# A change to a kernel

A Trainium2 kernel in Tile. Each change is traced through the code before it is run; then its result is given, and at the end why.

## The inputs

From the reference program:

~~~python
D_MODEL = 1024
BATCH = 1
SEQ = 256
DEPTH = 2
CHUNK = 64
Q_BLOCK = 128
NORM_EPS = 1e-6
NEG_INF = -1e30
N_EVEN = (DEPTH + 1) // 2
N_ODD = DEPTH // 2
RWKV_HEAD_DIM = 64
RWKV_WIDTH = D_MODEL // 2
RWKV_HEADS = RWKV_WIDTH // RWKV_HEAD_DIM
DECAY_LORA = 64
ICLR_LORA = 64
GATE_LORA = 160
RWKV_GN_EPS = 1e-5 * RWKV_HEAD_DIM
RWKV_SPLITS = (RWKV_WIDTH, 2 * RWKV_WIDTH, 3 * RWKV_WIDTH,
               3 * RWKV_WIDTH + DECAY_LORA, 3 * RWKV_WIDTH + DECAY_LORA + ICLR_LORA)
RWKV_COLS = 3 * RWKV_WIDTH + DECAY_LORA + ICLR_LORA + GATE_LORA
S5_WIDTH = D_MODEL - RWKV_WIDTH
S5_GROUP = 16
S5_GROUPS = S5_WIDTH // S5_GROUP
S5_STATE = 64
S5_DT_MIN = 1e-3
S5_DT_MAX = 1e-1
IN_COLS = RWKV_COLS + S5_WIDTH
MIX_WIDTH = RWKV_WIDTH + S5_WIDTH
DIFF_HEAD_DIM = 64
DIFF_V_DIM = 2 * DIFF_HEAD_DIM
DIFF_HEADS = D_MODEL // DIFF_V_DIM
DIFF_WIDTH = DIFF_HEADS * DIFF_V_DIM
MEM_LEN = 256
MEM_HEADS = 4
MEM_HEAD_DIM = D_MODEL // MEM_HEADS
D_FF = 2816
N_EXPERTS = 8
TOP_K = 2
def setup_inputs(seed=0):
    out = dict(first_inputs(seed))
    for name, value in second_inputs(seed + 1).items():
        if name != "x":
            out[name + "_2"] = value
    return out
def setup_inputs(seed=0):
    import zlib
    import numpy as np
    out = dict(_drawn_inputs(seed))
    spreads = {}
    factors = {'norm_xattn': 4.273,
     'norm_mem': 4.042,
     'xa_q_gain': 4.222,
     'xa_k_gain': 3.902,
     'rw_k_k': 8.0,
     's5_lam_re': 64.0,
     's5_b_glu': 2.932,
     'da_lam_q1': 4.105,
     'norm1_g_2': 5.443,
     'q_norm_g_2': 48.912,
     'k_norm_g_2': 44.296,
     'sg_norm_g_2': 64.0,
     'norm2_g_2': 21.605,
     'moe_b_router': 4.763,
     'sg_b_2': 8.0}
    for name, (base, spread) in spreads.items():
        noise = np.random.default_rng([zlib.crc32(name.encode()), seed]).standard_normal(out[name].shape)
        drawn = base * np.exp(spread * noise) if base else spread * noise
        out[name] = jnp.asarray(drawn.astype(out[name].dtype))
    for name, factor in factors.items():
        out[name] = (out[name] * factor).astype(out[name].dtype)
    return out
~~~

## The kernel

This version passes the check below. Parts that the changes do not touch are left out, as marked.

~~~python
import math
from contextlib import ExitStack
import numpy as np
import concourse.bass as bass
import concourse.tile as tile
from concourse import mybir
from concourse.masks import make_identity
F32 = mybir.dt.float32
F32R = mybir.dt.float32r
I32 = mybir.dt.int32
U32 = mybir.dt.uint32
AF = mybir.ActivationFunctionType
ALU = mybir.AluOpType
AX = mybir.AxisListType.X
PSUM = bass.MemoryType.PSUM
EPS = 1e-6
NEG = -1e30
PHASES = ["mix0", "xa0", "ff0", "mix1", "xa1", "ff1", "b0", "bf0", "b1", "bf1"]
JB = 2
LX = 2
LD = 3
LB = 3
LM = 3
SD = 2
RQ = 9
RQ2 = 4
SC = 0
# ... lines 28 to 33 stand in the diff
NE = 6
NP = 2
NR = 1
NM = 1
ZN = 2
EI = 2
SE = 2
SG = 1
WBUF = (6, 6, 1024)
BUFS = {"mix0": (3, 2, 1024)}
ZB = ["WA", "G0", "k0", "r0", "v0", "k1", "r1", "v1", "u0", "u1", "u2", "u3", "k2", "r2", "v2", "k3", "r3", "v3", "G1", "Z"]
def s_tiles(blocks):
    a = np.stack(blocks).reshape(len(blocks) // 2, 2, 8, 128, 128)
    return np.ascontiguousarray(a.transpose(0, 3, 1, 2, 4)).reshape(-1, 128, 2048)
def m_tiles(w):
    n = w.shape[1] // 512
    k = w.shape[0] // 512
    a = w.reshape(k, 4, 128, n, 512).transpose(3, 0, 2, 1, 4)
    return np.ascontiguousarray(a).reshape(n * k, 128, 2048)
def d_tiles(w):
    a = w.reshape(-1, 2, 128, 1024).transpose(0, 2, 1, 3)
    return np.ascontiguousarray(a).reshape(-1, 128, 2048)
def col_blocks(w):
    return [w[:, i:i + 128] for i in range(0, w.shape[1], 128)]
def tok(a):
    return np.ascontiguousarray(a.reshape(2, 128, -1).transpose(1, 0, 2))
def layout(I, phases):
    A = {}
    cols, off = [], {}
    def col(name, v):
        v = np.asarray(v, np.float32).reshape(-1, 128).T
        off[name] = (sum(c.shape[1] for c in cols), v.shape[1])
        cols.append(v)
    def dup(v):
        return np.concatenate([v, v])
    A["x"] = tok(I["x"][0])
    A["mem"] = tok(I["mem"][0])
    for l in range(2):
        for n in ("norm_mix", "norm_xattn", "norm_mem", "norm_ffn"):
            col(n + str(l), I[n][l])
        for n in ("xa_q_gain", "xa_k_gain"):
            col(n + str(l), I[n][l])
    for l in range(2):
        A["w_kv%d" % l] = m_tiles(I["xa_w_kv"][l])
        A["w_q%d" % l] = m_tiles(I["xa_w_q"][l])
# ... lines 79 to 174 left out
def build(tc, dram, off, out, phases):
    nc = tc.nc
    ctx = ExitStack()
    cp = ctx.enter_context(tc.tile_pool(name="cp", bufs=1))
# ... lines 179 to 181 left out
    pp = ctx.enter_context(tc.tile_pool(name="pp", bufs=1, space=PSUM))
# ... lines 183 to 208 left out
    np_ = ctx.enter_context(tc.tile_pool(name="np", bufs=1, side="right", reuse_waits="tile"))
# ... lines 210 to 236 left out
    def drive(*gens, bg=iter(()), slow=iter(()), every=1):
        nonlocal rounds
        gens = list(gens)
        while gens:
            for g in list(gens):
                try:
                    next(g)
                except StopIteration:
                    gens.remove(g)
            rounds += 1
            if rounds % every == 0:
                next(slow, None)
            if pace is None:
                next(bg, None)
            else:
                with tc.issue_after(pace.ins):
                    next(bg, None)
    def every(g, n):
        while True:
            for _ in range(n):
                next(g, None)
# ... lines 258 to 264 left out
    def idle(n):
        for _ in range(n):
            yield
    def chain(*fns):
        for f in fns:
            yield from f
    def mm3(ps, ah, al, bh, bl, st, sp):
        T.matmul(ps, ah, bh, start=st, stop=False)
        T.matmul(ps, ah, bl, start=False, stop=False)
        T.matmul(ps, al, bh, start=False, stop=sp)
# ... lines 275 to 311 left out
    def norm_new(gain, tag="C", xp=None):
        p = xp or np_
# ... lines 314 to 327 left out
        ps = psA((128, 4, 128), tag)
# ... lines 329 to 351 left out
    def norm_end(nm):
        hi, lo, ss, gain, tag = nm[:5]
        n = 1024 // (junk_at or (ap, 512))[1]
        while n > 1:
# ... lines 356 to 363 left out
    def norm_T(x, gain, tag="C", xp=None):
# ... lines 365 to 368 left out
        nm = norm_new(gain, tag, xp)
# ... lines 370 to 376 left out
        ps = psC((128, 2, 128))
# ... lines 378 to 383 left out
    def proj_M(xh, xl, name, c, tag=None):
        ps = [psA(tag=tag) for _ in range(2)]
        for j in range(2):
            w = wt(name, 2 * c + j)
            for kk in range(4):
                k = 4 * j + kk
                for t in range(2):
                    ts = slice(t * 128, t * 128 + 128)
                    mm3(ps[t], xh[:, k, ts], xl[:, k, ts], *w(kk * 512, 512), k == 0, k == 7)
                yield
        return ps
    def run(g):
        while True:
            try:
                next(g)
            except StopIteration as e:
                return e.value
    def down_acc(y, xh, xl, name, i, first, last):
        w = wt(name, i)
        for kk in range(2):
            k = 2 * i + kk
            for n in range(2):
                for t in range(2):
                    ts = slice(t * 128, t * 128 + 128)
                    mm3(y[t][n], xh(k)[:, ts], xl(k)[:, ts], *w(kk * 1024 + n * 512, 512),
                        k == 2 * first, k == 2 * last + 1)
    def down_last(y, xh, xl, name, tiles):
        nonlocal ready
        w = [wt(name, j) for j in tiles]
        nm = norm_new(nxt) if nxt else None
        tr = []
        for g, (n, t) in enumerate(((0, 0), (0, 1), (1, 0), (1, 1))):
            s = slice(n * 512, n * 512 + 512)
            ts = slice(t * 128, t * 128 + 128)
            with tc.issue_after(tr[g - 2].ins) if nm and g >= 2 else ExitStack():
                for j, wj in zip(tiles, w):
                    for kk in range(2):
                        k = 2 * j + kk
                        mm3(y[t][n], xh(k)[:, ts], xl(k)[:, ts], *wj(kk * 1024 + n * 512, 512), False, k == 2 * tiles[-1] + 1)
            V.tensor_tensor(h[:, t, s], y[t][n], h[:, t, s], op=ALU.add)
            if nm:
                tr.append(norm_part(nm, ht, n, t))
            else:
                nc.sync.dma_start(out[t * 128:t * 128 + 128, s], h[:, t, s])
        if nm:
            ready = norm_end(nm)
    def out_proj(xh, xl, name, last=2, order=(0, 1, 2, 3)):
        y = [[psA(tag=g) for _ in range(2)] for g in "AD"]
# ... lines 432 to 439 stand in the diff
            m = [m2[:, t] for t in range(2)]
        for t in range(2):
            nc.sync.dma_start(m[t], dram("mem")[:, t])
        xh, xl, rm = norm_T(m, "norm_mem%d" % l, tag, xp)
# ... lines 444 to 452 stand in the diff
                for a in range(2):
                    s = slice(a * 256, a * 256 + 256)
                    V.tensor_scalar(kn[t][:, s], kn[t][:, s], ks[t][:, a:a + 1], None, op0=ALU.mult)
                pt = psC((128, 4, 128))
                for b in range(4):
                    T.transpose(pt[:, b], kn[t][:, b * 128:(b + 1) * 128], ident)
                for b in range(2):
# ... lines 460 to 466 stand in the diff
                for kk in range(4):
                    k = 4 * j + kk
                    for t in range(2):
                        ts = slice(t * 128, t * 128 + 128)
                        wh, wl = w(kk * 512, 512)
                        mm3(ps[t], xh[:, k, ts], xl[:, k, ts], wh, wl, k == 0, k == 7)
                    yield
                if pend:
                    heads_T(*pend)
                    pend = None
# ... lines 477 to 482 stand in the diff
                S.copy(kn[t], ps[t])
# ... lines 484 to 493 stand in the diff
            if st is None:
                j = ap.tile([128, 512], F32, tag="junk", name="hj", bufs=JB)
            else:
                j = st.tile([128, 256], F32, tag="junk", name="hj", bufs=JB if st is ap else 1)
            if nh <= 2:
                for a in range(nh):
                    jj = j if st is not None else j[:, a * d:(a + 1) * d]
                    x = src[t][:, a * d:(a + 1) * d]
                    S.activation(jj, x, AF.Square, accum_out=ss[:, t, a:a + 1])
            else:
                S.activation(j[:, :nh * d], src[t][:, :nh * d], AF.Square)
# ... lines 505 to 517 stand in the diff
            rq = head_norm([q[:, t] for t in range(2)], rm, 2, 256)
            qT = ap.tile([128, 4, 256], F32, tag="qT", name="qT", bufs=2)
            for b2 in range(2):
                pt = psC((128, 2, 2, 128))
                for a in range(2):
                    for t in range(2):
                        b = 2 * b2 + a
                        T.transpose(pt[:, a, t], q[:, t, b * 128:(b + 1) * 128], ident)
                S.copy(qT[:, 2 * b2:2 * b2 + 2].rearrange("p a t -> p (a t)"), pt.rearrange("p a t c -> p (a t c)"))
            yield
            pT = ap.tile([128, 2, 2, 256], F32, tag="pT", name="pT", bufs=2)
            for t in range(2):
                sc = psB((128, 2, 256))
                for a in range(2):
                    for d in range(2):
                        T.matmul(sc[:, a], qT[:, 2 * a + d, t * 128:(t + 1) * 128], kT[:, 4 * c + 2 * a + d],
                                 start=d == 0, stop=d == 1)
                nm = ap.tile([128, 2], F32, tag="nm", name="nm", bufs=2)
                V.tensor_reduce(nm, sc, axis=AX, op=ALU.max, negate=True)
                nb = ap.tile([128, 2], F32, tag="nb", name="nb", bufs=2)
                V.tensor_tensor(nb, nm, rq[t], op=ALU.mult)
                p = ap.tile([128, 2, 256], F32, tag="p", name="p", bufs=2)
                sm = ap.tile([128, 2], F32, tag="sm", name="sm", bufs=2)
                for a in range(2):
                    S.activation(p[:, a], sc[:, a], AF.Exp, bias=nb[:, a:a + 1], scale=rq[t][:, a:a + 1],
                                 accum_out=sm[:, a:a + 1])
                rc = ap.tile([128, 2], F32, tag="rc", name="rc", bufs=2)
                V.reciprocal(rc, sm)
                for a in range(2):
                    V.tensor_scalar(p[:, a], p[:, a], rc[:, a:a + 1], None, op0=ALU.mult)
                yield
                pt = psC((128, 2, 2, 128))
                for a in range(2):
                    for m in range(2):
# ... lines 552 to 557 stand in the diff
                    b = 2 * b2 + a
                    for m in range(2):
                        T.matmul(po[:, a], v[:, m, c * 512 + b * 128:c * 512 + (b + 1) * 128], pT[:, b // 2, m],
                                 start=m == 0, stop=m == 1)
                s = slice(4 * c + 2 * b2, 4 * c + 2 * b2 + 2)
# ... lines 563 to 569 stand in the diff
        xh, xl, rm = norm_T(ht, "norm_mix1")
        dist = ap.tile([128, 384], F32, name="dist")
        S.dma_start(dist, dram("dist"))
        dr = ap.tile([128, 384], F32R, name="dr")
        G.tensor_scalar(dr, dist, 1.0, None, op0=ALU.mult)
        si = ap.tile([128, 8, 128], F32R, name="si")
        for i in range(8):
            G.tensor_scalar(si[:, i], ident, 2.0 ** -(i + 1), None, op0=ALU.mult)
        ones = ap.tile([128, 128], F32, name="ones")
        G.memset(ones, 1.0)
        lp = ap.tile([128, 2], F32, name="lp")
        V.tensor_tensor(lp[:, 0:1], col("lam_q1"), col("lam_k1"), op=ALU.mult)
        V.tensor_tensor(lp[:, 1:2], col("lam_q2"), col("lam_k2"), op=ALU.mult)
        pl = psC()
        T.matmul(pl[:, :2], ones, lp, start=True, stop=True)
        le = ap.tile([128, 2], F32, name="le")
        S.activation(le, pl[:, :2], AF.Exp)
        nlam = ap.tile([128, 1], F32, name="nlam")
        V.tensor_tensor(nlam, le[:, 1:2], le[:, 0:1], op=ALU.subtract)
        V.tensor_scalar(nlam, nlam, -linit, None, op0=ALU.add)
        gk = ap.tile([128, 1], F32, name="dgk")
        V.scalar_tensor_tensor(gk, col("da_q_gain"), 0.125, col("da_k_gain"), op0=ALU.mult, op1=ALU.mult)
        gs = ap.tile([128, 1], F32, name="dgs")
        V.tensor_scalar(gs, col("da_sub_gain"), 1.0 - linit, None, op0=ALU.mult)
        oh = ap.tile([128, 8, 256], F32R, name="oTh")
        ol = ap.tile([128, 8, 256], F32R, name="oTl")
        def qk(c, scale):
            ps = yield from proj_M(xh, xl, "w_qkv", c, tags[0])
            qn = ap.tile([128, 2, 512], F32, tag="qn", name="qn", bufs=2)
            for t in range(2):
                S.copy(qn[:, t], ps[t])
            rq = head_norm([qn[:, t] for t in range(2)], rm, 8, 64)
            for t in range(2):
                q3 = qn[:, t].rearrange("p (a b) -> p a b", a=8)
                V.tensor_tensor(q3, q3, rq[t][:, :, None].to_broadcast([128, 8, 64]), op=ALU.mult)
            yield
            qT = ap.tile([128, 4, 256], F32, tag="dqT" if scale is None else "dkT", name="dqT", bufs=2)
            for b2 in range(2):
                pt = psC((128, 2, 2, 128))
                for a in range(2):
                    for t in range(2):
                        b = 2 * b2 + a
# ... lines 612 to 619 left out
        def qkv(c):
            qT = yield from qk(c, None)
            kT = yield from qk(2 + c, gk)
            ps = yield from proj_M(xh, xl, "w_qkv", 4 + c, tags[0])
# ... lines 624 to 626 left out
            qkvs[c] = (qT, kT, v)
        def attn(c):
            qT, kT, v = qkvs[c]
            po = [psA((128, 4, 128), "A") for _ in range(2)]
            for i2 in range(2):
                pts = [psC((128, 3, 128)) for _ in range(2)]
                for t in range(2):
                    n = 128 * (t + 1)
                    sc = [psB((128, 2, 256)) for _ in range(2)]
                    for x in range(2):
# ... lines 637 to 639 left out
                        for a in range(2):
                            g = slice(64 * a, 64 * a + 64)
                            pm = T.matmul(sc[a][:, x, :n], qT[g, i, t * 128:t * 128 + 128], kT[g, i, :n],
# ... lines 643 to 658 left out
                    yield pm
                    for x in range(2):
                        for m in range(t + 1):
                            pm = T.transpose(pts[x][:, t + m], p[:, 0, x, m * 128:(m + 1) * 128], ident)
                    yield pm
                for x in range(2):
                    i = 2 * i2 + x
                    at = ap.tile([128, 3, 128], F32, tag="at", name="at", bufs=2)
                    S.copy(at, pts[x])
                    hs = slice(i * 128, i * 128 + 128)
                    T.matmul(po[0][:, i], at[:, 0], v[:, 0, hs], start=True, stop=True)
                    T.matmul(po[1][:, i], at[:, 1], v[:, 0, hs], start=True, stop=False)
                    pm = T.matmul(po[1][:, i], at[:, 2], v[:, 1, hs], start=False, stop=True)
                yield pm
            ss = ap.tile([128, 2, 4], F32, tag="oss", name="oss", bufs=2)
            ons = []
            for t in range(2):
                on = ap.tile([128, 4, 128], F32, tag="qn", name="on", bufs=2)
                S.copy(on, po[t])
                j = ap.tile([128, 512], F32, tag="junk", name="hj", bufs=JB)
                S.activation(j, on.rearrange("p a b -> p (a b)"), AF.Square)
                V.tensor_reduce(ss[:, t], j.rearrange("p (a b) -> p a b", a=4), axis=AX, op=ALU.add)
                ons.append(on)
            ro2 = rms_of(ss.rearrange("p t n -> p (t n)"), 8, 128, EPS)
            yield None
            for t in range(2):
                on, ro = ons[t], ro2[:, 4 * t:4 * t + 4]
                V.tensor_tensor(on, on, ro[:, :, None].to_broadcast([128, 4, 128]), op=ALU.mult)
                pt = psC((128, 4, 128))
                for i in range(4):
                    pm = T.transpose(pt[:, i], on[:, i], ident)
                split(oh[:, 4 * c:4 * c + 4, t * 128:(t + 1) * 128], ol[:, 4 * c:4 * c + 4, t * 128:(t + 1) * 128],
                      pt, gs)
                yield pm
        def paced(g):
            nonlocal pace
            for pm in g:
                pace = None
                yield
        tags, qkvs = [None], {}
        for _ in qkv(0):
# ... lines 700 to 706 stand in the diff
        drive(paced(attn(0)), bg=every(bg, R0))
        drive(bg)
        pace = None
        drive(paced(attn(1)), bg=every(kv, R1))
        drive(kv)
        pace = None
        out_proj(oh, ol, "w_dao", LD)
    def conv3(ps, l, name, b):
        o = ap.tile([128, 256], F32, tag=name, name=name, bufs=4)
        w = [col("%s%d_%d" % (name, l, i), b) for i in range(3)]
        S.activation(o, ps, AF.Copy, scale=w[1])
        V.scalar_tensor_tensor(o[:, 1:], ps[:, :255], w[0], o[:, 1:], op0=ALU.mult, op1=ALU.add)
        V.scalar_tensor_tensor(o[:, :255], ps[:, 1:], w[2], o[:, :255], op0=ALU.mult, op1=ALU.add)
        return o
    def block2(l):
        wn = "w_in%d" % l
        xh, xl, rm = norm_T(ht, "norm1_%d" % l)
        rope = ap.tile([128, 2, 2, 64], F32, name="rope")
        S.dma_start(rope.rearrange("p a b c -> p (a b c)"), dram("rope").rearrange("p a b -> p (a b)"))
        rows = ap.tile([128, 512], F32, name="rows")
        S.dma_start(rows, dram("rows%d" % l))
        sgw = ap.tile([128, 4, 128], F32, name="sgw")
        S.dma_start(sgw.rearrange("p a b -> p (a b)"), dram("sgw%d" % l))
        cg = ap.tile([128, 2, 2, 64], F32, name="cg")
        sg = ap.tile([128, 2, 2, 64], F32, name="sg")
        G.tensor_scalar(rows[:, :128], rows[:, :128], 0.125, None, op0=ALU.mult)
        for i in range(2):
            gr = rows[:, i * 128:i * 128 + 64]
            gw = rows[:, i * 128 + 64:i * 128 + 128]
            G.tensor_tensor(cg[:, i], rope[:, :, 0], gr[:, None, :].to_broadcast([128, 2, 64]), op=ALU.mult)
            G.tensor_tensor(sg[:, i], rope[:, :, 1], gw[:, None, :].to_broadcast([128, 2, 64]), op=ALU.mult)
        mh = ap.tile([128, 8, 256], F32R, name="oTh")
        ml = ap.tile([128, 8, 256], F32R, name="oTl")
        def rotate(out, ps, i, t, n):
            x = ps.rearrange("p (n a f c) -> p n a f c", n=n, a=2, f=2)
            c = cg[:, i, t][:, None, :].to_broadcast([128, n, 64])
            s = sg[:, i, t].rearrange("p (a f c) -> p a f c", a=2, f=2)
            sw = ap.tile([128, n, 2, 2, 16], F32, tag="sw%d" % n, name="sw", bufs=2)
            for f in range(2):
                V.tensor_tensor(sw[:, :, :, f], x[:, :, :, 1 - f],
                                s[:, None, :, f].to_broadcast([128, n, 2, 16]), op=ALU.mult)
            V.tensor_tensor(out, ps.rearrange("p (n c) -> p n c", n=n), c, op=ALU.mult)
            V.tensor_tensor(out, out, sw.rearrange("p n a f c -> p n (a f c)"), op=ALU.add)
        psq = run(proj_M(xh, xl, wn, 0))
# ... lines 751 to 757 left out
        psk = run(proj_M(xh, xl, wn, 1))
# ... lines 759 to 780 left out
        kT = ap.tile([128, 2, 256], F32, name="bkT")
        def attn():
# ... lines 783 to 786 left out
            S.copy(kT.rearrange("p g t -> p (g t)"), pt.rearrange("p g t c -> p (g t c)"))
            yield
            def soft(g, t):
                sc = [psB((128, 2, 256)) if t == 0 else psA((128, 2, 256), "D") for _ in range(2)]
                for b in range(2):
                    for x in range(2):
                        r = slice(64 * x, 64 * x + 64)
                        T.matmul(sc[x][:, b], qT[r, 2 * g + b, t * 128:t * 128 + 128], kT[r, g], start=True, stop=True)
# ... lines 795 to 831 left out
            for u in [(g, t) for g in range(2) for t in range(2)] + [None, None]:
# ... lines 833 to 835 left out
                if len(pend) > 1 or not u and pend:
                    e = pend.pop(0)
                    yield from turn(*e)
# ... lines 839 to 841 left out
        def rest():
            pss = yield from proj_M(xh, xl, wn, 2, "A")
# ... lines 844 to 852 left out
            psx = yield from proj_M(xh, xl, wn, 3, "A")
# ... lines 854 to 861 left out
                    T.matmul(pg[:, t, i], sgw[:, i], vn[:, t, i * 64:(i + 1) * 64], start=True, stop=True)
            for t in range(2):
                V.tensor_tensor(go[:, t].rearrange("p (a b) -> p a b", a=4), pg[:, t],
                                colr("sg_b%d" % l)[:, :, None].to_broadcast([128, 4, 64]), op=ALU.add)
                V.tensor_tensor(go[:, t], go[:, t], su[:, t], op=ALU.mult)
            yield
            pt = psC((128, 2, 2, 128))
            for b in range(2):
                for t in range(2):
                    T.transpose(pt[:, b, t], go[:, t, b * 128:(b + 1) * 128], ident)
            split(mh[:, 4:6].rearrange("p a t -> p (a t)"), ml[:, 4:6].rearrange("p a t -> p (a t)"),
                  pt.rearrange("p a t c -> p (a t c)"))
            yield
            for b in range(2):
                pt = psC((128, 2, 2, 128))
                for t in range(2):
                    T.transpose(pt[:, 0, t], cx[:, t, b * 128:(b + 1) * 128], ident)
                    T.transpose(pt[:, 1, t], cb[:, t, b * 128:(b + 1) * 128], ident)
                o = conv3(pt[:, 0].rearrange("p t c -> p (t c)"), l, "conv", b)
                V.tensor_tensor(o, o, pt[:, 1].rearrange("p t c -> p (t c)"), op=ALU.mult)
                split(mh[:, 6 + b], ml[:, 6 + b], o)
                yield
        f = rest()
        drive(attn(), bg=every(f, RB))
        drive(f)
        out_proj(mh, ml, "w_out%d" % l, LB, (2, 3, 0, 1))
    def mix0():
        nonlocal junk_at
        with tc.tile_pool(name="z", bufs=1, reuse_waits="tile") as zp:
            rrow = zp.tile([128, 256], F32, name="rrow")
            yab = zp.tile([128, 8, 256], F32, tag="yab", name="yab", bufs=1)
            uT = zp.tile([128, 4, 256], F32, name="uT")
            def zpair(i):
                w = wt("w_z", i)
                for b in range(2):
                    n = ZB[2 * i + b]
                    if n == "Z":
                        continue
                    ps = psA((128, 256), "A")
                    for k in range(8):
                        mm3(ps, *w((b * 8 + k) * 128, 128), xh[:, k], xl[:, k], k == 0, k == 7)
                        if k == 3:
# ... lines 904 to 910 stand in the diff
                xh, xl, rm = norm_T(ht, "norm_mix0", xp=zxp)
                bcast_row(rm, zp, rrow)
                with tc.tile_pool(name="s5prep", bufs=1, reuse_waits="tile") as sp:
                    s5c = s5_prep(zp, sp)
                def s5():
                    zx.close()
                    sp = s5x.enter_context(tc.tile_pool(name="s5", bufs=1, side="right", reuse_waits="tile"))
                    yield from s5_table(sp, s5c)
                    yield from s5_main(sp, s5c, yab, uT)
                rwkv(rp, zpair, yab, uT, rrow, s5())
                s5x.close()
            with tc.tile_pool(name="mo", bufs=1, reuse_waits="tile") as sp:
                junk_at = (sp, 512)
                s5_glu(sp, s5c, yab)
                mh = sp.tile([128, 8, 256], F32R, name="mh")
                ml = sp.tile([128, 8, 256], F32R, name="ml")
                for k in range(8):
                    split(mh[:, k], ml[:, k], yab[:, k])
                out_proj(mh, ml, "w_hyo", LM)
                junk_at = None
    def rwkv(rp, zpair, ya, uT, rrow, s5g):
        def load(name, n, rows=128):
            t = rp.tile([rows, n], F32, name=name)
            S.dma_start(t, dram(name))
            return t
        rwc = load("rwc", 962)
        wau, gu0, gu1 = load("wau", 512), load("gu0", 512), load("gu1", 512, 32)
        mAR, lm, eye = rwc[:, :128], rwc[:, 128:512], rwc[:, 512:576]
        smask, hsel, hblk = rwc[:, 576:832], rwc[:, 832:834], rwc[:, 834:962]
        om = rp.tile([128, 15], F32, name="om")
        V.tensor_scalar(om, colr("mu"), -1.0, 1.0, op0=ALU.mult, op1=ALU.add)
        oka = rp.tile([128, 4], F32, name="oka")
        V.tensor_scalar(oka, colr("rw_k_a"), -1.0, 1.0, op0=ALU.mult, op1=ALU.add)
        hw0 = rp.tile([128, 8], F32, name="hw0")
        V.tensor_scalar(hw0[:, :4], colr("rw_w0"), 0.5, None, op0=ALU.mult)
        V.tensor_scalar(hw0[:, 4:], colr("rw_a0"), 0.5, None, op0=ALU.mult)
        blocks = [n for n in ZB if n[0] not in "uZ"]
        zero = rp.tile([128, 128], F32, name="zero")
        G.memset(zero, 0.0)
        eyeb = eye[:, None, :].to_broadcast([128, 4, 64])
        mb = mAR[:, None, :].to_broadcast([128, 4, 128])
        def lmb(j):
            return lm[:, j * 64:(j + 1) * 64][:, None, :].to_broadcast([128, 4, 64])
        def e(name, shape=(128, 256)):
            return rp.tile(list(shape), F32, tag="e", name=name, bufs=NE)
        def t2(name, shape, n=2):
            return mp.tile(list(shape), F32, tag=name, name=name, bufs=n)
        def t3(name, shape, n=2):
            return rp.tile(list(shape), F32, tag=name, name=name, bufs=n)
        def shift(n, ps, o):
            i = blocks.index(n)
            zs = e("zs")
            V.tensor_tensor(zs, ps, rrow, op=ALU.mult)
            S.activation(o, zs, AF.Copy, scale=om[:, i:i + 1])
            V.scalar_tensor_tensor(o[:, 1:], zs[:, :255], col("mu", i), o[:, 1:], op0=ALU.mult, op1=ALU.add)
            return o
        z = {}
        def zgen():
            for i in range(len(ZB) // 2):
                for r in zpair(i):
                    if r is not None:
                        m, ps = r
                        if m[0] == "u":
                            V.tensor_tensor(uT[:, int(m[1])], ps, rrow, op=ALU.mult)
                            z[m] = None
                        else:
                            o = rp.tile([128, 256], F32, tag="z" + m[0], name="z" + m, bufs={"W": 1, "G": 2, "v": 4}.get(m[0], 3))
                            z[m] = shift(m, ps, o)
                            if m == "WA":
                                S.activation(o[:64], o[:64], AF.Tanh)
                            elif m[0] == "G":
                                S.activation(o, o, AF.Tanh, scale=0.5)
                                G.tensor_scalar(o, o, 0.5, 0.5, op0=ALU.mult, op1=ALU.add)
                    yield
# ... lines 985 to 991 stand in the diff
                next(zg)
            return z[n]
        ROWQ = ((0, 0), (1, 1), (0, 1), (1, 0))
        ROWH = ((0, 0), (1, 1), (1, 0), (0, 1))
        QQ = ((0, 0), (0, 1), (1, 0), (1, 1))
        half = (slice(0, 64), slice(64, 128))
        def blocks_of(order, *fns):
            nonlocal pace
            for c2 in range(2):
                for pair in (order[:2], order[2:]):
                    for fn in fns:
                        for hh, q in pair:
                            pace = fn(2 * c2 + q, 2 * hh + c2, half[hh], half[q], hh, q, c2) or pace
        def turn(out, x):
            nonlocal pace
            for c2 in range(2):
                pace = T.transpose(out(c2), x(c2), ident)
        def two(c2):
            return slice(2 * c2, 2 * c2 + 2)
        def ch(x):
            return x.rearrange("p (c t) -> p c t", c=4)
        cdec = -0.5 * math.exp(-0.5)
        st = {}
        def ew(p):
            wa = need("WA")
            k, r, v = need("k%d" % p), need("r%d" % p), need("v%d" % p)
            ps = slice(p * 128, p * 128 + 128)
            pw = psB((128, 256))
            T.matmul(pw, wau[:64, ps], wa[:64], start=True, stop=True)
            pa = psB((128, 256))
            T.matmul(pa, wau[64:, ps], wa[64:], start=True, stop=True)
            th = e("th")
            S.activation(th, pw, AF.Tanh, scale=0.5, bias=hw0[:, p:p + 1])
            G.tensor_scalar(th, th, 1.0, None, op0=ALU.add)
            kq, sq = e("kq"), e("sq")
            S.activation(sq, k, AF.Square, scale=col("rw_k_k", p))
            S.activation(kq, k, AF.Copy, scale=col("rw_k_k", p))
            a = e("a")
            S.activation(a, pa, AF.Tanh, scale=0.5, bias=hw0[:, 4 + p:5 + p])
            G.tensor_scalar(a, a, 0.5, 0.5, op0=ALU.mult, op1=ALU.add)
            pn = psC((128, 2, 2))
# ... lines 1033 to 1036 left out
            D = t3("D", (128, 4, 65), 4)
            G.memset(D[:, :, 0:1], 1.0)
            S.activation(D[:, :, 1:], ch(th), AF.Exp, scale=cdec)
# ... lines 1040 to 1043 left out
            yield from idle(EI)
# ... lines 1045 to 1050 left out
            KR = t3("KR", (128, 2, 4, 64), NP)
            V.tensor_tensor(KR[:, 0], ch(kq), D[:, :, :64], op=ALU.mult)
            V.tensor_tensor(KR[:, 1], ch(r), D[:, :, 1:], op=ALU.mult)
# ... lines 1054 to 1066 left out
            st[p] = (D, KR, b, kt, v)
            yield
        def mat(p):
            D, KR, b, kt, v = st[p]
# ... lines 1071 to 1146 left out
            for q in range(2):
                S.copy(MT[:, q::2], pm[q][:, 0])
                V.tensor_tensor(ST[:, q + 1:4:2], pm[q][:, 2, :2 - q], D[:, q:3:2, 64:65].to_broadcast([128, 2 - q, 64]), op=ALU.mult)
                V.tensor_tensor(HT[:, q::2], pm[q][:, 1], KR[:, 1, q::2], op=ALU.add)
            yield
            for c in range(1, 3):
# ... lines 1153 to 1155 left out
                V.scalar_tensor_tensor(ST[:, c + 1], pS, D[:, c, 64:65], ST[:, c + 1], op0=ALU.mult, op1=ALU.add)
# ... lines 1157 to 1193 left out
        def slow():
            while "u3" not in z or len(z) < 19:
                yield
            yield from s5g
# ... lines 1198 to 1201 left out
        drive(ew(0), ew(1))
        next(kv)
        mp = mctx.enter_context(tc.tile_pool(name="mat", bufs=1, reuse_waits="tile"))
        drive(chain(mat(0), mat(2)), chain(idle(SG), mat(1), mat(3)), chain(ew(2), ew(3)),
              bg=chain(every_n(zrest(), ZN), kv), slow=slow, every=SE)
        drive(kv)
        drive(slow)
# ... lines 1209 to 1337 left out
        pc, ps = q["pw"][7]
# ... lines 1339 to 1416 left out
    def moe():
# ... lines 1418 to 1468 left out
        def gather(cs, first=False):
# ... lines 1470 to 1474 left out
            xh = ap.tile([128, 8, 2, 128], F32R, tag="xeh", name="xeh", bufs=2)
            xl = ap.tile([128, 8, 2, 128], F32R, tag="xel", name="xel", bufs=2)
            for k2 in range(4):
# ... lines 1478 to 1485 left out
                for a in range(2):
                    k = 2 * k2 + a
                    split(xh[:, k, :n], xl[:, k, :n], pt[:, a, :n], col("norm_ffn1", k))
# ... lines 1489 to 1500 left out
            return xh, xl, ot, rs
        def expert(base, xh, xl, ot, rs, x, g, scatter=None, mid=None, first=False):
# ... lines 1503 to 1511 left out
            for c in range(7):
                pg, pu = [psA(tag=a) for a in "AD"] if first and c == 0 else [psB(), psB()]
                for m, ps in ((0, pg), (1, pu)):
                    for jj in range(2):
                        w = wt("w_moe", base + (c * 6 + m * 2 + jj))
                        for kk in range(4):
                            k = 4 * jj + kk
                            mm3(ps, xh[:, k, x], xl[:, k, x], *w(kk * 512, 512), k == 0, k == 7)
# ... lines 1520 to 1566 left out
    def ffn(l):
        xh, xl, rm = norm_T(ht, "norm_ffn0" if l is None else "norm2_%d" % l)
# ... lines 1569 to 1571 left out
        def t256(name, bufs=2):
# ... lines 1573 to 1575 left out
        for kh in range(2):
            for j in range(2):
                for b in range(2):
                    for k in range(4 * kh, 4 * kh + 4):
                        mm3(first[j][b], *w2[j]((b * 8 + k) * 128, 128), xh[:, k], xl[:, k], k == 0, k == 7)
        y = [[psA(tag=g) for _ in range(2)] for g in "AD"]
        for j in range(22):
            if j < 2:
                ps = first[j]
            else:
                w = wt(wu, j)
                pj = psB((128, 2, 256))
                ps = [pj[:, b] for b in range(2)]
                for b in range(2):
                    for k in range(8):
                        mm3(ps[b], *w((b * 8 + k) * 128, 128), xh[:, k], xl[:, k], k == 0, k == 7)
            if j >= 3 and j % 2 == 1 and j < 21:
                down_acc(y, lambda k: hts[k][0], lambda k: hts[k][1], wd, j // 2 - 1, 0, -1)
            g, u, th = t256("fg"), t256("fu"), t256("th")
            V.tensor_tensor(g, ps[0], rrow, op=ALU.mult)
            if l is None:
                V.scalar_tensor_tensor(u, ps[1], 0.5, rrow, op0=ALU.mult, op1=ALU.mult)
            else:
                V.tensor_tensor(u, ps[1], rrow, op=ALU.mult)
                g, u = conv3(g, l, "fconv", j), conv3(u, l, "fconv", 22 + j)
            S.activation(th, g, AF.Tanh, scale=0.5)
            V.scalar_tensor_tensor(th, th, 1.0, g, op0=ALU.add, op1=ALU.mult)
            V.scalar_tensor_tensor(th, th, 1.0 if l is None else 0.5, u, op0=ALU.mult, op1=ALU.mult)
            hh = ap.tile([128, 256], F32R, tag="hh", name="hh", bufs=6)
            hl = ap.tile([128, 256], F32R, tag="hl", name="hl", bufs=6)
            split(hh, hl, th)
            hts[j] = (hh, hl)
        down_last(y, lambda k: hts[k][0], lambda k: hts[k][1], wd, (9, 10))
    gains = {"xa0": "norm_xattn0", "ff0": "norm_ffn0", "mix1": "norm_mix1", "xa1": "norm_xattn1", "ff1": "norm_ffn1",
             "b0": "norm1_0", "bf0": "norm2_0", "b1": "norm1_1", "bf1": "norm2_1"}
    rqx = None
    for pi, ph in enumerate(phases):
        nxt = gains[phases[pi + 1]] if pi + 1 < len(phases) else None
        if BUFS.get(ph, WBUF) != (nraw, nw, rawc):
            if wp is not None:
                wctx.close()
            wctx = ExitStack()
            nraw, nw, rawc = BUFS.get(ph, WBUF)
            wp = wctx.enter_context(tc.tile_pool(name="wp", bufs=1, reuse_waits="tile"))
        if ph in ("xa1", "ff1") and rqx is None:
            rqx = ExitStack()
            rqn = rqx.enter_context(tc.tile_pool(name="rq", bufs=1, reuse_waits="tile"))
        if ph == "ff1":
            rq, raw_i = (rqn, rqx.enter_context(
                tc.tile_pool(name="rq2", bufs=1, side="right", reuse_waits="tile"))), -1
        with tc.tile_pool(name=ph, bufs=1, reuse_waits="tile") as ap:
            if ph == "mix0":
# ... lines 1628 to 1637 stand in the diff
            elif ph == "ff0":
                ffn(None)
            elif ph == "ff1":
                moe()
                rq = None
            elif ph in ("b0", "b1"):
                block2(int(ph[1]))
            elif ph in ("bf0", "bf1"):
                ffn(int(ph[2]))
        if ph == "ff1" or ph == "xa1" and "ff1" not in phases:
            rqx.close()
    wctx.close()
    for l in mem_ctx:
        mem_ctx[l].close()
    if phases[-1] == "ff1":
        nc.sync.dma_start(out.rearrange("(t p) d -> p t d", p=128), h)
    ctx.close()
def make(inputs, phases=PHASES):
    import concourse.bacc as bacc
    I = {k: np.asarray(v) for k, v in inputs.items()}
    A, off = layout(I, phases)
    nc = bacc.Bacc("TRN2", target_bir_lowering=False, num_devices=1)
    aps = {}
    def dram(name):
        if name not in aps:
            a = A[name]
            aps[name] = nc.dram_tensor("in_" + name, a.shape, mybir.dt.from_np(a.dtype), kind="ExternalInput").ap()
        return aps[name]
    out = nc.dram_tensor("out", (256, 1024), F32, kind="ExternalOutput").ap()
    with tile.TileContext(nc, schedule_with_timeline_sim=True) as tc:
        build(tc, dram, off, out, phases)
    return nc, {"in_" + n: A[n] for n in aps}
def kernel(**inputs):
    from concourse.bass_utils import run_bass_kernel_spmd
    nc, arrays = make(inputs)
    r = run_bass_kernel_spmd(nc, [arrays], core_ids=[0])
    return r.results[0]["out"].reshape(1, 256, 1024)
~~~

## The check

Each version is built for the chip and then run in the instruction-level simulator with its race detector on. The run must end, and the outputs must be finite and agree with the reference within bounds. A version can fail by a data race, a semaphore race, a deadlock, NaN or inf, wrong values, a read of memory that it has not written, or a refusal by the build. The simulator fills memory that was never written with NaN and refuses most reads of bytes that still belong to an earlier tile. Tile gives a tile its slot at its first write; tiles of one tag take their slots in the order in which the code first writes them, while other ready work may be reordered; a deadlock over slots is found when the kernel is built. The race detector takes semaphore waits and drains, with what follows from them, as order. Queue order serves between TensorE's matmuls and transposes, except in the row-tile case below; on another engine it does not order a compute instruction's write after an earlier compute instruction's read, whatever the distance. It also counts as data races, when nothing orders them, two engines on one PSUM bank and 32-partition quadrant, reads included; two matmuls from different row tiles of one tiling mode into one bank and quadrant; and two Pool instructions in which different Q7 cores both read or both write the same 16 partitions, the cores being counted from each operand's start partition. A wait on an engine's compute instruction covers its earlier compute instructions. Most reads of SBUF or PSUM bytes last written under another tensor's name are refused, padding included.

## Change 1, to the kernel above

~~~diff
--- before.py
+++ after.py
@@ -28,6 +28,7 @@
 GC = 3
 RB = 2
 XI, XP = 8, ('A', None)
+XK = 10
 KV_ORD = ((0, 1, 2, 3), (0, 2, 1, 3))
 R0 = 2
 R1 = 2
@@ -432,8 +433,8 @@
         for i in order[:last]:
             down_acc(y, lambda k: xh[:, k], lambda k: xl[:, k], name, i, order[0], -1)
         down_last(y, lambda k: xh[:, k], lambda k: xl[:, k], name, order[last:])
-    mem_state, mem_pools, mem_ctx = {}, {}, {}
-    def mem_kv(l, tag, st, xp=None):
+    mem_state, mem_ctx, vdone = {}, {}, set()
+    def mem_kv(l, tag, st, xp=None, order=None):
         m = [wp.tile([128, 1024], F32, tag="raw", name="mem", bufs=nraw) for _ in range(2)] if rawc == 1024 else None
         if m is None:
             m2 = wp.tile([128, 2, 1024], F32, tag="raw", name="mem", bufs=nraw)
@@ -444,9 +445,7 @@
         gk = ap.tile([128, 2], F32, tag="gk", name="gk", bufs=1)
         V.scalar_tensor_tensor(gk, colr("xa_q_gain%d" % l), 1.0 / 16.0, colr("xa_k_gain%d" % l),
                                op0=ALU.mult, op1=ALU.mult)
-        p = mem_pools[l]
-        kT, v = p.tile([128, 8, 256], F32, name="kT"), p.tile([128, 2, 1024], F32, name="v")
-        mem_state[l] = (kT, v)
+        kT, v = mem_state.get((l, "k")), mem_state.get((l, "v"))
         yield
         def heads_T(c, kn, ks):
             for t in range(2):
@@ -460,7 +459,7 @@
                     S.activation(kT[:, 4 * c + b:4 * c + 4:2, t * 128:t * 128 + 128], pt[:, b::2], AF.Copy,
                                  scale=gk[:, b:b + 1])
         pend = None
-        for c in KV_ORD[l]:
+        for c in order or KV_ORD[l]:
             ps = [psA(tag=tag) for _ in range(2)]
             for j in range(2):
                 w = wt("w_kv%d" % l, 2 * c + j)
@@ -477,6 +476,7 @@
             if c >= 2:
                 for t in range(2):
                     S.activation(v[:, t, (c - 2) * 512:(c - 1) * 512], ps[t], AF.Copy, scale=rm[t])
+                vdone.add((l, c))
                 continue
             kn = [st.tile([128, 512], F32, tag="kn", name="kn", bufs=2) for _ in range(2)]
             for t in range(2):
@@ -484,10 +484,11 @@
             pend = (c, kn, head_norm(kn, rm, 2, 256, st))
         if pend:
             heads_T(*pend)
-    def open_kv(l):
-        mem_ctx[l] = ExitStack()
-        mem_pools[l] = mem_ctx[l].enter_context(
-            tc.tile_pool(name="kv%d" % l, bufs=1, side="right", reuse_waits="tile"))
+    def open_kv(l, part):
+        mem_ctx.setdefault(l, ExitStack())
+        p = mem_ctx[l].enter_context(
+            tc.tile_pool(name="kv%d%s" % (l, part), bufs=1, side="right", reuse_waits="tile"))
+        mem_state[l, part] = p.tile([128, 8, 256] if part == "k" else [128, 2, 1024], F32, name="kT" if part == "k" else "v")
     def head_norm(src, rm, nh, d, st=None):
         ss = ap.tile([128, 2, nh], F32, tag="hn%d" % nh, name="hn", bufs=2)
         for t in range(2):
@@ -505,13 +506,13 @@
                 V.tensor_reduce(ss[:, t], j[:, :nh * d].rearrange("p (a b) -> p a b", b=d), axis=AX, op=ALU.add)
         z = rms_fold(ss, nh, d, EPS, rm)
         return [z[:, t] for t in range(2)]
-    def xattn(l):
-        kT, v = mem_state[l]
+    def xattn(l, kv=None):
+        kT, v = mem_state[l, "k"], mem_state[l, "v"]
         xh, xl, rm = norm_T(ht, "norm_xattn%d" % l)
         oh = ap.tile([128, 8, 256], F32R, tag="oTh", name="oTh", bufs=1)
         ol = ap.tile([128, 8, 256], F32R, tag="oTl", name="oTl", bufs=1)
         def attn(c):
-            ps = yield from proj_M(xh, xl, "w_q%d" % l, c)
+            ps = yield from proj_M(xh, xl, "w_q%d" % l, c, "A" if kv else None)
             q = ap.tile([128, 2, 512], F32, tag="q", name="q", bufs=2)
             for t in range(2):
                 S.copy(q[:, t], ps[t])
@@ -552,6 +553,8 @@
                         T.transpose(pt[:, a, m], p[:, a, m * 128:(m + 1) * 128], ident)
                 V.tensor_copy(pT[:, :, :, t * 128:(t + 1) * 128], pt)
                 yield
+            while (l, 2 + c) not in vdone:
+                next(fill)
             for b2 in range(2):
                 po = psA((128, 2, 256), XP[c]) if XP[c] else psB((128, 2, 256))
                 for a in range(2):
@@ -563,7 +566,11 @@
                 split(oh[:, s].rearrange("p a t -> p (a t)"), ol[:, s].rearrange("p a t -> p (a t)"),
                       po.rearrange("p a t -> p (a t)"))
                 yield
-        drive(attn(0), chain(idle(XI), attn(1)))
+        if kv:
+            next(kv)
+        fill = chain(idle(XK), kv or ())
+        drive(attn(0), chain(idle(XI), attn(1)), bg=fill)
+        drive(fill)
         out_proj(oh, ol, "w_o%d" % l, LX)
     def diff_attn():
         linit = 0.8 - 0.6 * math.exp(-0.3)
@@ -700,7 +707,8 @@
             pass
         tags[0] = "D"
         pace = None
-        open_kv(1)
+        open_kv(1, "k")
+        open_kv(1, "v")
         kv = mem_kv(1, "D", ap, ap)
         next(kv)
         bg = qkv(1)
@@ -904,7 +912,7 @@
                             yield None
                     yield n, ps
             with tc.tile_pool(name="rw", bufs=1, reuse_waits="tile") as rp:
-                open_kv(0)
+                open_kv(0, "k")
                 zx, s5x = ExitStack(), ExitStack()
                 zxp = zx.enter_context(tc.tile_pool(name="zx", bufs=1, side="right", reuse_waits="tile"))
                 junk_at = (zxp, 512)
@@ -985,7 +993,7 @@
         zg = zgen()
         nonlocal junk_at
         junk_at = (rp, 256)
-        kv = mem_kv(0, "D", rp)
+        kv = mem_kv(0, "D", rp, order=(0, 1))
         mctx = ExitStack()
         def need(n):
             while n not in z:
@@ -1628,10 +1636,15 @@
                 mix0()
             elif ph in ("xa0", "xa1"):
                 l = int(ph[2])
-                if l not in mem_state:
-                    open_kv(l)
+                if (l, "k") not in mem_state:
+                    open_kv(l, "k")
+                    open_kv(l, "v")
                     drive(mem_kv(l, "D", ap, ap))
-                xattn(l)
+                if (l, "v") not in mem_state:
+                    open_kv(l, "v")
+                    xattn(l, mem_kv(l, "D", ap, ap, (2, 3)))
+                else:
+                    xattn(l)
                 mem_ctx[l].close()
             elif ph == "mix1":
                 diff_attn()
~~~

### Trace

1. Hunks in order.
 - `XK = 10` is a new constant.
 - `mem_pools` goes and the set `vdone` arrives; `mem_kv` gains `order`.
 - `mem_kv` fetches `kT`, `v` with `mem_state.get`, either of which may be None.
 - The loop runs over `order or KV_ORD[l]`; `vdone.add((l, c))` follows the `v` writes.
 - `open_kv(l, part)` opens one right-side pool per part and creates its tile (8 KiB per partition each).
 - `xattn(l, kv=None)` takes projection tag "A" when `kv` is given, has a `while ... next(fill)` gate, and drives `fill` in the background.
 - mix1 opens "k" and "v"; mix0 opens "k" only and runs `order=(0, 1)`.
 - Dispatch: xa0 opens "v" and passes `mem_kv(l, "D", ap, ap, (2, 3))`.

2. Does the None `v` in mix0 get used? With order (0, 1), `if c >= 2` never holds, so `v[...]` is not touched. At c=0 `pend` is set; at c=1 after j=0 `heads_T` runs for c=0; the last `if pend` runs it for c=1. The writes are `kT[:, 4 * c + b:4 * c + 4:2, ...]` for b=0,1, t=0,1: blocks 0,2,1,3 and then 4,6,5,7. All eight blocks of `kT` are written under the same tile that xa0 reads as `kT[:, 4 * c + 2 * a + d]`.

3. Who writes `v` before PV reads it? In xa0, `open_kv(0, "v")` precedes both `xattn` and the first `next(kv)`, so both fetch the same tile object. kv's c=2 writes columns 0..511 and c=3 columns 512..1023, for t=0,1. `attn(c)` reads `c * 512 + b * 128` for b=0..3, so attn(0) needs c=2 and attn(1) needs c=3. The gate `(l, 2 + c) not in vdone` names exactly these pairs, and `add` comes after both activations. The writes are therefore traced before the reads, and Tile can record the dependency.

4. Can `next(fill)` raise StopIteration inside `attn`? That would be a RuntimeError, because `vdone.add((l, 3))` falls in the same advance that ends kv: after c=3 there is no further yield. The rounds must be counted.
 `attn` yields 8 times in `proj_M`, once after `qT`, and 4 times in the t loop, so the gate is met on its 14th call. attn(0) reaches it in round 14, attn(1) (after `idle(8)`, first call in round 9) in round 22.
 `fill` advances once at the end of each round. Advances 1 to 10 are idle; the initial kv yield was consumed by `if kv: next(kv)`. Advance 11 gives c=2 yield 1, so after round 13 c=2 is at yield 3.

5. In round 14 the gate advances: 14 to 18 give c=2 yields 4 to 8; advance 19 does the activations, adds (0, 2), and runs on to c=3 yield 1. The loop stops there without StopIteration. Round 14's own background step is advance 20, c=3 yield 2. After that the number at the end of round r is r + 6: round 15 yield 3, round 20 yield 8 (advance 26), round 21 advance 27. Advance 27 adds (0, 3) and ends the generator; `next(bg, None)` swallows the StopIteration. In round 22 attn(1) finds (0, 3) present and never calls `next`. The margin is one round, but the count is fixed at build time. The later `drive(fill)` merely removes an exhausted generator.

6. Is the generator ever entered twice at once? `attn` and `fill` are stepped at different lines of `drive`, and `fill` does not call `attn`. The closure variable is assigned before `drive`. No reentry occurs.

7. xa1: mix1 opens both parts before `mem_kv(1, ...)`, and `drive(kv)` finishes it, adding (1, 2) and (1, 3). `kv` is None, `kv or ()` gives an empty iterable, and the gate is skipped. The projection tag remains None there.

8. PSUM tags: could "A" deadlock? attn(0)'s two projection tiles are copied out by `S.copy(q[:, t], ps[t])` in call 9. attn(1) takes two in rounds 9 to 16 and frees them at its call 9, round 17. In rounds 14 and 15 attn(0) asks for `po` with `XP[0]` = 'A'. The slot count is in left-out lines; suppose two. Then `po` waits for attn(1)'s copies, whose matmuls come later in code. Those need `xh`, `xl` and weights: attn(1)'s second `wt` was requested in round 13. They write tiles of "A" already first written in round 9, and q has `bufs=2`. None of them needs `po`, so they are ready work that may go ahead of it, and the wait has no cycle.

9. Tag "D": kv takes two tiles for c=2 and two for c=3; each pair is drained by the `v` activations before the next pair is written. With the projections moved to "A" and `po` on "A" or psB, no attention tile sits on "D" until `out_proj`, after `drive(fill)`. The activations read PSUM on ScalarE and write SBUF in F32, which is legal there.

10. Two norms alive together: the operand pair of `norm_T(ht, ...)` is in `np_` by `p = xp or np_`, while memory's is in `ap`. Both `rm` values live on: attn uses one in `head_norm`, kv the other as `scale=rm[t]`. mix1's order is the same: `norm_T(ht, "norm_mix1")`, then `next(kv)` with `ap, ap`, then `qkv(1)` reading the first `rm`. The body of `norm_T` is partly left out, but these two sequences pose the same lifetimes. `gk` is rewritten and unread, which harms nothing.

11. Memory input: `wp` for xa0 has `rawc` 1024 and six raw buffers, so the two-tile branch is taken. Each is filled by `nc.sync.dma_start` before `norm_T` reads it. They precede the query weights in tag order and are freed by the norm, with no dependency on later weights.

12. Space: mix0 loses 8 KiB. In xa0 the printed `ap` tiles are 16 (oTh/oTl), 8 (q), 8 (qT), 8 (pT), 4 (p) and 4 (junk) KiB, plus the norm's operand pair, 16 KiB if both are full [128, 8, 256]. That is about 64 KiB, beside 16 KiB of kv. mix1 holds the same norm pair and kv with 16 for oTh/oTl, 8 for qn, 16 for dqT/dkT, 7 for dr, dist and si, 4 kn, 4 junk, 3 at and its values, above that sum under the same `WBUF`. The full total cannot be formed.

13. Pool stack: kv0k opens before `zx` and `s5`, which close first; kv0v opens on top in xa0, and one ExitStack closes v then k. The final closes act on empty stacks.

14. Weighing: the riskiest new access is attn(1)'s read of `v` behind the gate. It is closed by `vdone.add((l, c))`, with advance 27 in round 21 avoiding the StopIteration. The "A" wait is acyclic. The forecast is a pass, with residual doubt in the left-out norm and pool lines.

Verdict before the run: it passes the check (chance of passing: 84 in 100).

### Result

The version passed the check. It also gave the right result on a Trainium2 chip.

## Why change 1 passed

A near version read memory that it had not written, or went out of bounds:

~~~text
RuntimeError: Attempt to read data for sbuf tensor v_4161 (id: 553) accessed memory that's potentially conflicting with
  - R_3221 (line 1349, 
~~~

From that version to this one:

~~~diff
--- before.py
+++ after.py
@@ -29,5 +29,5 @@
 RB = 2
 XI, XP = 8, ('A', None)
-XK = 9
+XK = 10
 KV_ORD = ((0, 1, 2, 3), (0, 2, 1, 3))
 R0 = 2
@@ -434,5 +434,5 @@
             down_acc(y, lambda k: xh[:, k], lambda k: xl[:, k], name, i, order[0], -1)
         down_last(y, lambda k: xh[:, k], lambda k: xl[:, k], name, order[last:])
-    mem_state, mem_ctx = {}, {}
+    mem_state, mem_ctx, vdone = {}, {}, set()
     def mem_kv(l, tag, st, xp=None, order=None):
         m = [wp.tile([128, 1024], F32, tag="raw", name="mem", bufs=nraw) for _ in range(2)] if rawc == 1024 else None
@@ -477,4 +477,5 @@
                 for t in range(2):
                     S.activation(v[:, t, (c - 2) * 512:(c - 1) * 512], ps[t], AF.Copy, scale=rm[t])
+                vdone.add((l, c))
                 continue
             kn = [st.tile([128, 512], F32, tag="kn", name="kn", bufs=2) for _ in range(2)]
@@ -553,4 +554,6 @@
                 V.tensor_copy(pT[:, :, :, t * 128:(t + 1) * 128], pt)
                 yield
+            while (l, 2 + c) not in vdone:
+                next(fill)
             for b2 in range(2):
                 po = psA((128, 2, 256), XP[c]) if XP[c] else psB((128, 2, 256))
~~~

The deciding rule comes from the code and the near version's message: Tile can order a read after a write only if the write is traced first, and the simulator refuses most reads of bytes still owned by an earlier tile.

`v` is now filled in xa0, in the background of the attention that reads it. attn(0) reaches its first `v` read on call 14, in round 14, after 13 advances of `fill`. The activations for c=2 come on advance 19. `while (l, 2 + c) not in vdone:` pulls advances 14 to 19 there, and `vdone.add((l, c))` follows both activations. attn(1) arrives in round 22; c=3 ends on advance 27, in round 21, so its loop calls nothing and no StopIteration escapes.

The near version lacks the set, the add and the gate. With `XK = 9`, c=2 is written on advance 18 and c=3 on advance 26, while the reads come after 13 and 21 advances. Both reads are traced before their writes, so nothing orders them behind. Its message names `v_4161` over memory of `R_3221`, an earlier tile. The first pair is likely attn(0)'s matmul on `v`; the message does not say which. `XK` is not the cure: without the gate, 10 writes one advance later. That combination was not run.

The trace in hindsight. Steps 3 to 5 decided it: the gate's key matches the columns read, and the counts hold on recount (advance 19 for c=2, advance 27 in round 21 for c=3, reads in rounds 14 and 22).

Step 14 names attn(1)'s read; the loop itself works only at attn(0), whose six pulls also bring c=3 in before round 22. Without them only 21 advances would come before round 22, short of the 27 that c=3 needs.

Step 8 supposed two slots for tag "A", and steps 10 and 12 leaned on left-out norm and pool lines. The pass settles that the build finds no slot deadlock and has the space, and that the checker finds no clash between the two norms. The chip gave the right result as well.

To carry over. When a tile's producer becomes a background generator driven beside its reader, count the advances before the first read, and find the line that forces the write to be traced first without running the generator past its end.
